# A change to a kernel

A Trainium2 kernel in raw Bass. Each change is traced through the code before it is run; then its result is given, and at the end why.

## The inputs

From the reference program:

~~~python
D_MODEL = 1024
BATCH = 1
SEQ = 512
DEPTH = 1
MEM_LEN = 256
HEAD_DIM = 64
CONV_CH = D_MODEL // 4
ATTN_HEADS = (3 * D_MODEL // 4) // HEAD_DIM
ATTN_WIDTH = ATTN_HEADS * HEAD_DIM
MIX_WIDTH = CONV_CH + ATTN_WIDTH
IN_WIDTH = 2 * CONV_CH + 3 * ATTN_WIDTH
CONV_KERNEL = 31
DILATED_BRANCHES = ((128, 1), (512, 4), (2048, 16))
ROPE_THETA = 10000.0
MEM_HEADS = 4
MEM_HEAD_DIM = D_MODEL // MEM_HEADS
N_GROUPS = 4
EXPERTS_PER_GROUP = 8
N_EXPERTS = N_GROUPS * EXPERTS_PER_GROUP
TOP_K = 2
EXPERT_FF = D_MODEL // 2
DISPATCH_BLOCK = 256
NORM_EPS = 1e-6
LN_EPS = 1e-5
N_HEADS_ATTN = 8
D_ATTN = N_HEADS_ATTN * HEAD_DIM
Q_BLOCK = 128
D_SSM = D_MODEL // 2
SSM_GROUP = 16
N_SSM_GROUPS = D_SSM // SSM_GROUP
SSM_STATE = 64
DT_MIN = 1e-3
DT_MAX = 1e-1
N_EXPERT_GROUPS = 4
N_EXPERTS_2 = N_EXPERT_GROUPS * EXPERTS_PER_GROUP
D_EXPERT = D_MODEL // 4
D_IN_PROJ = 3 * D_ATTN + N_HEADS_ATTN + D_SSM + 2 * D_MODEL
EPS = 1e-6
NEG_INF = -1e30
_drawn_inputs = setup_inputs
def setup_inputs(seed=0):
    out = dict(first_inputs(seed))
    for name, value in second_inputs(seed + 1).items():
        if name != "x":
            out[name + "_2"] = value
    return out
def setup_inputs(seed=0):
    import zlib
    import numpy as np
    out = dict(_drawn_inputs(seed))
    spreads = {}
    factors = {'xattn_norm_g': 4.065,
     'mem_norm_g': 3.891,
     'b_router': 5.224,
     'norm_mix_g_2': 3.472,
     'q_norm_g_2': 8.0,
     'k_norm_g_2': 6.496,
     'ssm_A_re_2': 64.0,
     'ssm_B_re_2': 3.155,
     'ssm_B_im_2': 3.254,
     'b_router_group_2': 28.421,
     'b_router_expert_2': 17.942,
     'b_group': 3.398,
     'norm_ffn_g_2': 5.241}
    for name, (base, spread) in spreads.items():
        noise = np.random.default_rng([zlib.crc32(name.encode()), seed]).standard_normal(out[name].shape)
        drawn = base * np.exp(spread * noise) if base else spread * noise
        out[name] = __import__('jax').numpy.asarray(drawn.astype(out[name].dtype))
    for name, factor in factors.items():
        out[name] = (out[name] * factor).astype(out[name].dtype)
    return out
~~~

## The kernel

This version passes the check below. Parts that the changes do not touch are left out, as marked.

~~~python
import math
from contextlib import ExitStack
import numpy as np
import concourse.bass as bass
from concourse import mybir
P = 128
F32 = mybir.dt.float32
I32 = mybir.dt.int32
ACT = mybir.ActivationFunctionType
ALU = mybir.AluOpType
AX = mybir.AxisListType.X
D = 1024
SEQ = 512
T = SEQ // P
KD = D // P
# ... lines 16 to 19 left out
HEADS = 12
AW = 768
IN1 = 2816
MEM_HEADS = 4
NE = 32
NG = 4
# ... lines 26 to 32 stand in the diff
SS = 16
NU = 4
CH = 128
RING = 4
EXPERT_RING = 6
WORK = 12288
# ... lines 39 to 45 left out
for _name, _w in [
    ("mix_g", KD), ("xattn_g", KD), ("mem_g", KD), ("moe_g", KD), ("conv_out_g", 2), ("attn_out_g", 6),
    ("dw_b", 2), ("dw_w", 2 * TAPS), ("mix2_g", KD), ("ffn2_g", KD), ("qn_g", 1), ("kn_g", 1),
# ... lines 49 to 67 left out
def shared_semaphores():
# ... lines 69 to 83 left out
    for family, tags in (("sum", (("g1", 24), ("m4", 12), ("r3", 8), ("q5", 8), ("r5", 8), ("u", 4), ("glu", 4),
# ... lines 85 to 87 left out
        for tag, n in tags:
            shared[f"{tag}_{family}"] = (f"dense_{family}", base)
            base += n
    for what, n in (("gexp", 1), ("gshift", 1), ("hmid", 16), ("logits", T), ("onehot", 1), ("ranks", 1), ("slots", 1),
                    ("table", 1), ("vexp", 1), ("vshift", 1), ("comb", 2 * T)):
        shared[f"{what}9"] = (f"{what}6", n)
    shared["wr9_in"] = ("wr6_in", 32)
    for j in range(4):
        shared[f"yg9_{j}"] = (f"yg6_{j}", 32)
    for slot in range(RING):
        shared[f"w_landed1_{slot}"] = (f"w_landed0_{slot}", 16 * 16 // RING)
# ... lines 99 to 104 stand in the diff
        def sb(name, shape, dt=F32):
# ... lines 106 to 111 stand in the diff
            return sems[name]
        def wait(eng, name, count):
            eng.wait_ge(S(name), SHARED.get(name, (name, 0))[1] + count)
        ps = es.enter_context(nc.psum_tensor("ps", [P, 8, 512], F32))
        ring = sb("ring", [P, EXPERT_RING, KD * 512])
        spare = ring[:, RING:EXPERT_RING, :].rearrange("p a n -> p (a n)")
        x = sb("x", [P, T, D])
        hT = sb("hT", [P, KD, SEQ])
        xn = sb("xn", [P, T, D])
        work = sb("work", [P, WORK])
        cols = sb("cols", [P, NCOL])
        rows = sb("rows", [P, NROW])
        ident = sb("ident", [P, P])
        junk = sb("junk", [P, D])
        junk2 = spare[:, 0:D]
# ... lines 127 to 147 left out
        def end_stage(name, eng):
            stage_n[name] += 1
            eng.drain().then_inc(S("stage_done"), 1)
            wait(eng, "stage_done", 4 * stage_n[name])
# ... lines 152 to 172 left out
        for nm, c0 in (("q", 0), ("k", 512), ("v", 1024)):
# ... lines 174 to 182 left out
        for i, (nm, w, c0, c1) in enumerate(chunks):
# ... lines 184 to 186 left out
        def weight(nm):
            _, _, slot, kt, w = place[nm]
            return ring[:, slot, 0:kt * w].rearrange("p (k n) -> p k n", k=kt)
        def arrived(pe, nm):
            part, j, slot, _, _ = place[nm]
            wait(pe, f"w_landed{int(part)}_{slot}", 16 * (j // RING + 1))
        def load_part(sp, part):
            for i, (nm, w, c0, c1) in enumerate(chunks):
                if (i >= n_first) != part:
                    continue
                _, j, slot, _, _ = place[nm]
                if j >= RING:
                    wait(sp, f"w_used{int(part)}", j - RING + 1)
                sp.dma_start(weight(nm), w[:, c0:c1].rearrange("(k p) n -> p k n", p=P)).then_inc(
# ... lines 201 to 203 left out
        def norm_act(tag, src, width, tiles, dst, gain, at=0, eps=EPS):
# ... lines 205 to 209 left out
        def transposed_act(tag, dst, gain, n=KD):
            for k in range(0, n, 2):
                wait(nc.scalar, tag + "_turned", k + 1)
                nc.scalar.activation(dst(k), ps[:, k, 0:dst(k).shape[-1]], ACT.Identity, scale=gain(k))
        def norm_dve(tag, src, width, tiles, mid, dst, gain, at=0, eps=EPS):
# ... lines 215 to 223 left out
        def transposed_dve(tag, dst, gain, n=KD):
            for k in range(1, n, 2):
                wait(nc.vector, tag + "_turned", k + 1)
                nc.vector.tensor_scalar(dst(k), ps[:, k, 0:dst(k).shape[-1]], gain(k), None, ALU.mult)
        def norm_pool(tag, tiles, at=0):
# ... lines 229 to 231 left out
        def norm_pe(tag, mid, tiles, n=KD):
            for k in range(n):
# ... lines 234 to 237 left out
                last.then_inc(S(tag + "_turned"), 1)
# ... lines 239 to 246 left out
        def residual_pe(tag, src, names, part):
            for n, nm in enumerate(names):
                arrived(nc.tensor, nm)
                for t in range(T):
                    last = accumulate(ps[:, n * T + t, :],
                                      [(src(k)[:, t * P:t * P + P], weight(nm)[:, k, :]) for k in range(KD)])
                    last.then_inc(S(tag + "_sum"), 1)
                wait(nc.tensor, tag + "_sum", T * (n + 1))
                nc.tensor.sem_inc(S(f"w_used{part}"), 1)
        def residual_dve(tag):
            for n in range(2):
                for t in range(T):
                    wait(nc.vector, tag + "_sum", n * T + t + 1)
# ... lines 260 to 274 left out
        posf, ang, turns = xn[:, 1, 0:SEQ], xn[:, 1, SEQ:D], xn[:, 2, 0:SEQ]
# ... lines 276 to 281 left out
            def L(i):
                link("dve", dve, i)
# ... lines 284 to 294 left out
        def stage1_pe(pe):
# ... lines 296 to 298 left out
            for g in range(16 + 2):
                if g < 16:
# ... lines 301 to 307 left out
                    wv = weight(f"in{f // 4}")
# ... lines 309 to 311 left out
                    if g in (3, 7, 11, 15):
                        wait(pe, "g1_sum", g + 1)
                        pe.sem_inc(S("w_used0"), 1)
                f = g - 2 - QK0
                if f >= 0:
                    wait(pe, "raw_ready", f + 1)
                    if f >= 2:
                        wait(pe, "swap_used", f - 1)
# ... lines 320 to 323 left out
            for c, w in ((4, 512), (5, 256)):
# ... lines 325 to 332 left out
                pe.sem_inc(S("w_used0"), 1)
            wait(pe, "conv_done", 2)
            wait(pe, "swap_used", 12)
# ... lines 336 to 339 left out
            last.then_inc(S("conv_turned"), 1)
            end_stage("pe", pe)
        def stage1_act(act):
# ... lines 343 to 346 left out
            wait(act, "angles", 1)
            nc.scalar.activation(sin_t, sin_t, ACT.Sin)
            nc.scalar.activation(cos_t, cos_t, ACT.Sin).then_inc(S("sines"), 1)
            for g in range(24):
# ... lines 351 to 356 left out
                elif g < 16:
                    f = g - 4
                    if f >= 2:
                        wait(act, "rot_c_ready", f - 1)
                        wait(act, "swapped", f - 1)
                    if g == 4:
                        wait(act, "g1_out", 4)
                    nc.scalar.copy(raw(f), ps[:, g % 6, :]).then_inc(S("raw_ready"), 1)
                    wait(act, "raw_ready", f + 1)
                    act.sem_inc(S("g1_out"), 1)
                else:
                    t, c = (g - 16) % T, (g - 16) // T
                    w = 512 if c == 0 else 256
                    nc.scalar.copy(v1[:, t, c * 512:c * 512 + w], ps[:, g % 6, 0:w]).then_inc(S("g1_out"), 1)
            wait(act, "conv_turned", 1)
            nc.scalar.copy(ctok[:, 0:2, :], ps[:, 6, :].rearrange("p (t n) -> p t n", t=2))
            nc.scalar.copy(ctok[:, 2:4, :], ps[:, 7, :].rearrange("p (t n) -> p t n", t=2)).then_inc(S("ctok_in"), 1)
# ... lines 374 to 378 left out
            def L(i):
                link("dve", dve, i)
# ... lines 381 to 421 left out
                dve.scalar_tensor_tensor(rot_c(f), raw(f), scale, cos_t, ALU.mult, ALU.mult).then_inc(S("rot_c_ready"), 1)
# ... lines 423 to 438 left out
            dve.tensor_scalar(st[:, 32:36], st[:, 24:28], 1.0 / CONV, LN_EPS, ALU.mult, ALU.add).then_inc(S("ln_var"), 1)
# ... lines 440 to 447 left out
            dve.tensor_scalar(st[:, 32:36], st[:, 24:28], 1.0 / CONV, EPS, ALU.mult, ALU.add).then_inc(S("ln_var"), 1)
# ... lines 449 to 454 left out
        def stage1_pool(pool):
            norm_pool("n1", T)
            end_stage("pool", pool)
            for f in range(12):
                wait(pool, "rot_c_ready", f + 1)
                wait(pool, "swap_used", f + 1)
                if f < 6:
                    for hh in range(2):
                        r = slice(64 * hh, 64 * hh + 64)
                        nc.gpsimd.tensor_tensor(q1[r, 2 * f + hh, :], big2[r, f % 2, 0:512], big2[r, f % 2, 512:1024],
                                                ALU.add).then_inc(S("rotated"), 1)
                else:
                    nc.gpsimd.tensor_tensor(k1[:, f - 6, :], rot_c(f), rot_s(f), ALU.add).then_inc(S("rotated"), 1)
                wait(pool, "rotated", ROT(f))
            for i in range(2):
                wait(pool, "ln_var", i + 1)
                nc.gpsimd.tensor_tensor(st[:, 36:40], st[:, 32:36], halves[:, 0:T], ALU.pow).then_inc(S("ln_rstd"), 1)
# ... lines 472 to 565 left out
        def mem_pe(pe):
            norm_pe("n4", lambda t: memn[:, t, :], MT)
            end_stage("pe", pe)
            for c in range(2):
# ... lines 570 to 576 left out
                pe.sem_inc(S("w_used0"), 1)
            for c in range(2):
# ... lines 579 to 586 left out
                pe.sem_inc(S("w_used0"), 1)
            end_stage("pe", pe)
        def mem_act(act):
            wait(act, "zeros", 1)
            act.dma_start(ymid.rearrange("(r p) n -> p r n", p=P),
                          zeros.unsqueeze(1).to_broadcast([P, NBLK * SLOT // P, D])).then_inc(S("ymid_zeroed"), 16)
# ... lines 593 to 595 left out
            for g in range(12):
                wait(act, "m4_sum", g + 1)
                if g < 8:
                    nc.scalar.copy(kx[:, g, :], ps[:, g, 0:MEM]).then_inc(S("m4_out"), 1)
                else:
                    c, t = (g - 8) // 2, g % 2
                    nc.scalar.copy(vx[:, t, c * 512:c * 512 + 512], ps[:, g - 8, :]).then_inc(S("m4_out"), 1)
# ... lines 603 to 616 left out
        def xattn_pe(pe):
            norm_pe("n5", xn_tile, T)
            end_stage("pe", pe)
            for c in range(2):
# ... lines 621 to 626 left out
                pe.sem_inc(S("w_used0"), 1)
# ... lines 628 to 654 left out
        def xattn_act(act):
# ... lines 656 to 661 left out
            for i in range(NX + 1):
# ... lines 663 to 668 left out
                if i >= 1 and i % T == 0:
                    h = i // T - 1
                    for e in range(2):
                        wait(act, "x5_pv", 2 * h + e + 1)
                        nc.scalar.copy(hT[:, 2 * h + e, :], ps[:, 4 + e, :]).then_inc(S("x5_out"), 1)
            end_stage("act", act)
            end_stage("act", act)
        def xattn_dve(dve):
# ... lines 677 to 679 left out
            for i in range(NX + 1):
                if i < NX:
                    wait(dve, "x5_scores", i + 1)
                    dve.tensor_reduce(rden[:, i:i + 1], ps[:, i % 2, 0:MEM], AX, ALU.max).then_inc(S("x5_rmax"), 1)
# ... lines 684 to 705 left out
        wr = A6.take(KD, NG + NE)
        E12 = A6.take(T, 2, NE)
        both = A6.take(T, NE)
        lg = A6.take(T, NG + NE)
        tmp_e = A6.take(T, NE)
        tmp_f = A6.take(T, NE)
        tg = A6.take(T, 8 * NG)
        cnt = A6.take(8, NE)
        Gb = A6.take(8, NTAB + 1)
        Bb = A6.take(8, NTAB)
        Ab = A6.take(8, SLOT)
        be_f = A6.take(NTAB, NE)
        dests = A6.take(8, 4)
# ... lines 719 to 727 stand in the diff
        hmid = nc.dram_tensor("hmid", [SEQ, D], F32).ap()
        ymid = nc.dram_tensor("ymid", [NBLK * SLOT, D], F32).ap()
        def moe_route_pe(pe, m):
            norm_pe(f"n{m}", xn_tile, T)
            end_stage("pe", pe)
            wait(pe, f"wr{m}_in", 32)
            for t in range(T):
                last = accumulate(ps[:, t, 0:NG + NE], [(hT[:, k, t * P:t * P + P], wr[:, k, :]) for k in range(KD)])
                last.then_inc(S(f"logits{m}"), 1)
            wait(pe, f"onehot{m}", 1)
            for t in range(T):
                last = accumulate(ps[:, 4, t * NE:t * NE + NE],
                                  [(ones[:, :], both[:, u, :]) for u in range(t)] + [(tri[:, :], both[:, t, :])])
            accumulate(ps[:, 5, 0:NE], [(ones[:, :], both[:, u, :]) for u in range(T)]).then_inc(S(f"ranks{m}"), 1)
            wait(pe, f"slots{m}", 1)
            accumulate(ps[0:SLOT, 6, 0:NTAB], [(Ab[:, c, :], Bb[:, c, :]) for c in range(8)]).then_inc(S(f"table{m}"), 1)
            end_stage("pe", pe)
        def moe_route_act(act, m, gain):
            norm_act(f"n{m}", x_tile, D, T, hT_tile, gains(gain))
            wait(act, f"n{m}_xn", T)
            act.dma_start(hmid.rearrange("(t p) n -> p t n", p=P), xn[:, :, :]).then_inc(S(f"hmid{m}"), 16)
# ... lines 749 to 753 left out
            wait(act, f"hmid{m}", 16)
            end_stage("act", act)
        def moe_route_dve(dve, m, gain, bias):
            def L(i):
                link("dve", dve, i)
# ... lines 759 to 791 left out
            dve.sem_inc(S(f"vshift{m}"), 1)
# ... lines 793 to 815 left out
            L(dve.tensor_tensor(Gb[:, :, :], dests[:, :, 0:1].to_broadcast(sh(NTAB + 1)),
                                row("iota_blk").unsqueeze(1).to_broadcast(sh(NTAB + 1)), ALU.is_ge))
            L(dve.tensor_tensor(Bb[:, :, :], Gb[:, :, 0:NTAB], Gb[:, :, 1:NTAB + 1], ALU.subtract))
            L(dve.tensor_reduce(dests[:, :, 1:2], Gb[:, :, 1:NTAB + 1], AX, ALU.add))
            L(dve.scalar_tensor_tensor(dests[:, :, 2], dests[:, :, 1], -float(SLOT), dests[:, :, 0], ALU.mult, ALU.add))
            L(dve.tensor_tensor(Ab[:, :, :], dests[:, :, 2:3].to_broadcast(sh(SLOT)),
                                row("iota_slot").unsqueeze(1).to_broadcast(sh(SLOT)), ALU.is_equal))
# ... lines 823 to 826 left out
            bshape = [1, NTAB, NE]
            L(dve.tensor_scalar(Gb[0:1, 0, 0:NTAB], row("iota_blk")[0:1, 0:NTAB], 1.0 / SLOT, None, ALU.mult))
            L(dve.tensor_tensor(be_f[0:1, :, :], Gb[0:1, 0, 0:NTAB].unsqueeze(2).to_broadcast(bshape),
                                cnt[0:1, 2, :].unsqueeze(1).to_broadcast(bshape), ALU.is_ge))
            L(dve.tensor_reduce(Gb[0:1, 1, 0:NTAB].unsqueeze(2), be_f[0:1, :, :], AX, ALU.add))
# ... lines 832 to 837 stand in the diff
        def moe_route_pool(pool, m, wg, wre):
            pool.dma_start(wr[:, :, 0:NG], wg.rearrange("(k p) n -> p k n", p=P)).then_inc(S(f"wr{m}_in"), 16)
            pool.dma_start(wr[:, :, NG:NG + NE], wre.rearrange("(k p) n -> p k n", p=P)).then_inc(S(f"wr{m}_in"), 16)
# ... lines 841 to 922 stand in the diff
                                  ).then_inc(S(f"xT{m}_ready"), 1)
# ... lines 924 to 986 stand in the diff
                if j >= 4:
                    wait(pool, f"comb{m}", j - 3)
                pool.indirect_dma_start(out=yg(j), out_offset=None, in_=ymid,
                                        in_offset=bass.IndirectOffsetOnAxis(ap=dest_i[:, j:j + 1], axis=0)
                                        ).then_inc(S(f"yg{m}_{j % 4}"), 16)
            end_stage("pool", pool)
        def combine_dve(dve, m):
            for j in range(8):
                t = j // 2
                wait(dve, f"yg{m}_{j % 4}", 16 * (j // 4 + 1))
# ... lines 997 to 1027 left out
        def final_act(act):
            wait(act, "yfree", 1)
            act.dma_start(final_g, a["final_norm_g"].unsqueeze(0).to_broadcast([P, D])).then_inc(S("fg_in"), 16)
# ... lines 1031 to 1037 left out
        def final_dve(dve):
            dve.sem_inc(S("yfree"), 1)
            wait(dve, "nf_sumsq", T)
            dve.tensor_scalar(st[:, 8:12], st[:, 0:4], 1.0 / D, EPS, ALU.mult, ALU.add).then_inc(S("nf_var"), 1)
# ... lines 1042 to 1054 left out
        def s5_prep_pe(pe):
# ... lines 1056 to 1060 left out
            pe.sem_inc(S("w_used1"), 1)
            wait(pe, "wf_in", 16)
            accumulate(ps[0:H2, 4, :], [(wfv[:, k, :], hT[:, k, :]) for k in range(KD)]).then_inc(S("f_sum"), 1)
# ... lines 1064 to 1079 left out
        def s5_prep_dve(dve):
            def L(i):
                link("dve", dve, i)
# ... lines 1083 to 1086 left out
            dve.sem_inc(S("sp_ra"), 1)
            L(dve.tensor_tensor(sc[:, 2, :], ai, sc[:, 0, :], ALU.mult))
            sin_cos_dve(dve, sc[:, 2, :], sc[:, 4, :], sc[:, 5, :], sc[:, 6, :], True)
            dve.sem_inc(S("sp_ang"), 1)
# ... lines 1091 to 1096 left out
            turn = wk_(4096, SS, CH)
# ... lines 1098 to 1108 left out
            dve.sem_inc(S("sp_tab"), 1)
# ... lines 1110 to 1141 left out
        def s5_pe(pe):
            for q in range(NU):
                wait(pe, "s5_padded", q + 1)
# ... lines 1145 to 1151 left out
                wait(pe, "s5_mats", q + 1)
                for j in range(4):
                    n = 4 * q + j
                    if n >= 2:
                        wait(pe, "s5_in_read", n - 1)
# ... lines 1157 to 1159 left out
                    last.then_inc(S("s5_in"), 1)
# ... lines 1161 to 1167 left out
        def s5_act(act):
            for q in range(NU):
# ... lines 1170 to 1177 left out
                for c in range(2):
                    for j in range(4):
                        for h in range(2):
                            g = 2 * j + h
                            nc.scalar.activation(BP[:, 4 * c + j, g * 16:g * 16 + 16],
                                                 Bbar[:, c, (4 * q + j) * 16:(4 * q + j) * 16 + 16], ACT.Identity,
                                                 scale=col("half", h)).then_inc(S("s5_pad_steps"), 1)
                            nc.scalar.activation(CP[:, 4 * c + j, h * 64:h * 64 + 64], Cn[:, c, :], ACT.Identity,
                                                 scale=col("group_of", g)).then_inc(S("s5_pad_steps"), 1)
                wait(act, "s5_pad_steps", 32 * (q + 1))
                act.sem_inc(S("s5_padded"), 1)
# ... lines 1189 to 1191 left out
                for h in range(2):
                    nc.scalar.copy(BT[:, 4 * h:4 * h + 4, :], ps[:, h, :].rearrange("p (a b) -> p a b", a=4)).then_inc(
                        S("s5_mat_steps"), 1)
                    nc.scalar.copy(CT[:, 4 * h:4 * h + 4, :], ps[:, 2 + h, :].rearrange("p (a b) -> p a b", a=4)
                                   ).then_inc(S("s5_mat_steps"), 1)
                wait(act, "s5_mat_steps", 4 * (q + 1))
                act.sem_inc(S("s5_mats"), 1)
            end_stage("act", act)
        def s5_dve(dve):
            def L(i):
                link("dve", dve, i)
            v4 = lambda v: v.rearrange("p (c t) -> p c t", t=CH)
            k = 0
            for q in range(NU):
                if q:
                    wait(dve, "s5_y", q)
                for j in range(4):
# ... lines 1209 to 1212 left out
                    wait(dve, "s5_in", s + 1)
                    if k >= 2:
                        wait(dve, "s5_added", 2 * (k - 1))
                    pb = prod[k % 2]
                    for o, (l, r) in enumerate(((re, C), (im, Sn), (im, C), (re, Sn))):
                        ins = dve.tensor_tensor(v4(pb[o]), l, r, ALU.mult).then_inc(S("s5_prod"), 1)
                    wait(dve, "s5_prod", 4 * (k + 1))
                    dve.sem_inc(S("s5_in_read"), 1)
                    k += 1
                wait(dve, "s5_added", 2 * k)
# ... lines 1223 to 1241 left out
                for j in range(4):
# ... lines 1243 to 1245 left out
                    wait(dve, "s5_added", 2 * (k - 1))
# ... lines 1247 to 1249 left out
                        dve.tensor_tensor(v4(pb[o]), l, r, ALU.mult).then_inc(S("s5_prod"), 1)
# ... lines 1251 to 1294 left out
            def L(i):
                link("dve", dve, i)
# ... lines 1297 to 1319 left out
        def fox_in_pe(pe):
            for c, nm in enumerate(("q", "k", "v")):
# ... lines 1322 to 1329 left out
                pe.sem_inc(S("w_used1"), 1)
# ... lines 1331 to 1337 left out
        def fox_in_act(act):
# ... lines 1339 to 1343 left out
            for g in range(12):
                wait(act, "fox_sum", g + 1)
                if g < 8:
# ... lines 1347 to 1350 left out
                    nc.scalar.copy(qk[:, g, :], ps[:, g, :]).then_inc(S("fox_out"), 1)
                else:
                    nc.scalar.copy(v2[:, g - 8, :], ps[:, g - 8, :]).then_inc(S("fox_out"), 1)
# ... lines 1354 to 1363 left out
        def fox_place(eng, i):
            for h in range(2):
                r = slice(64 * h, 64 * h + 64)
                dst = q2[r, 2 * i + h, :] if i < 4 else k2[r, i - 4, :]
# ... lines 1368 to 1374 left out
            def L(i):
                link("dve", dve, i)
# ... lines 1377 to 1413 left out
        def fox_pe(pe):
            wait(pe, "causal_in", 16)
            for i in range(N2 + 2):
                if i < N2:
# ... lines 1418 to 1423 left out
                    nc.tensor.matmul(ps[:, i % 2, n - P:n], ident[:, :], causal, start=False, stop=True).then_inc(
# ... lines 1425 to 1497 left out
        def mix2_pe(pe):
            for f in range(KD):
                c, i = f // 4, f % 4
                for b, (nm, src, kt) in enumerate((("ga", hT, KD), ("gs", hT, KD), ("pa", oT, 4), ("ps", ysT, 4))):
# ... lines 1502 to 1508 left out
                    accumulate(ps[:, 4 * (f % 2) + b, :], [(weight(f"{nm}{c}")[:, k, i * P:i * P + P], src[:, k, :])
                                                           for k in range(kt)]).then_inc(S("mx_sum"), 1)
                if i == 3:
                    wait(pe, "mx_sum", 4 * (f + 1))
                    pe.sem_inc(S("w_used1"), 4)
# ... lines 1514 to 1548 left out
        def _(sp):
            sp.dma_start(x[:, :, :], a["x"][0].rearrange("(t p) n -> p t n", p=P)).then_inc(S("x_in"), 16)
            for dst, src in ((cols[:, :], a["cols"]), (rows[:, :], a["rows"].to_broadcast([P, NROW])),
                             (ident[:, :], a["ident"]), (mask1[:, :], a["mask1"]),
                             (tri[:, :], a["tri"]), (tokid[:, :], a["tokid"]),
                             (posi[:, :], a["positions"].unsqueeze(0).to_broadcast([P, SEQ]))):
                sp.dma_start(dst, src).then_inc(S("par_in"), 16)
            wait(sp, "stage_done", 4)
# ... lines 1557 to 1567 stand in the diff
        @block.tensor
        def _(pe):
            wait(pe, "par_in", 16 * 7)
            stage1_pe(pe)
            attn1_pe(pe)
            mem_pe(pe)
            mix_pe(pe)
            residual_pe("r3", lambda k: hT[:, k, :], ["w_out0", "w_out1"], 0)
# ... lines 1576 to 1582 stand in the diff
            end_stage("pe", pe)
            s5_prep_pe(pe)
            s5_pe(pe)
            glu_pe(pe)
            fox_in_pe(pe)
# ... lines 1588 to 1594 stand in the diff
            stage1_act(act)
            act.dma_start(memx, a["mem"][0].rearrange("(t p) n -> p t n", p=P)).then_inc(S("mem_in"), 16)
            attn1_act(act)
            mem_act(act)
            norm_act("nm", o1, AW, T, lambda k: hT[:, k, :], mix_gain)
            end_stage("act", act)
# ... lines 1601 to 1607 stand in the diff
            s5_act(act)
            glu_act(act)
            fox_in_act(act)
# ... lines 1611 to 1617 stand in the diff
            stage1_dve(dve)
            attn1_dve(dve)
            mem_dve(dve)
            norm_dve("nm", o1, AW, T, o1, lambda k: hT[:, k, :], mix_gain)
            end_stage("dve", dve)
            residual_dve("r3")
# ... lines 1624 to 1630 stand in the diff
            s5_dve(dve)
            glu_dve(dve)
            fox_in_dve(dve)
# ... lines 1634 to 1640 stand in the diff
        def _(pool):
            nc.gpsimd.memset(ones[:, :], 1.0)
            stage1_pool(pool)
            end_stage("pool", pool)
            mem_pool(pool)
            norm_pool("nm", T)
# ... lines 1647 to 1740 left out
~~~

## The check

Each version is built for the chip and then run in the instruction-level simulator with its race detector on. The run must end, and the outputs must be finite and agree with the reference within bounds. A version can fail by a data race, a semaphore race, a deadlock, NaN or inf, wrong values, a read of memory that it has not written, or a refusal by the build. The simulator fills memory that was never written with NaN and refuses most reads of bytes that still belong to an earlier tile.

## Change 1, to the kernel above

~~~diff
--- before.py
+++ after.py
@@ -26,7 +26,7 @@
 EG = NE // NG
 SLOT = 64
 NBLK = 48
-NTAB = NBLK + 2
+NTAB = NBLK + 4
 FF1 = 512
 FF2 = 256
 H2 = 8
@@ -99,6 +99,21 @@
     shared["w_used1"] = ("w_used0", 16)
     return shared
 SHARED = shared_semaphores()
+def recycled_semaphores():
+    names = [f"{a}6{b}" for a in ("h", "xT", "hT", "silu", "tokcol", "y", "xg", "up", "down")
+             for b in {"h": ("_sum", "_ready", "_turned"), "xT": ("_turned", "_ready"), "hT": ("_ready",),
+                       "silu": ("",), "tokcol": ("",), "xg": ("_0", "_1", "_2", "_3"), "up": ("_0", "_1"),
+                       "down": ("_0", "_1"),
+                       "y": ("_ready", "_sum0", "_sum1", "_store0", "_store1", "_store2", "_store3")}[a]]
+    taken = {name.replace("6", "9"): name for name in names}
+    later = ("up9_2", "up9_3", "down9_2", "down9_3", "y9_sum2", "y9_sum3", "s5_added", "s5_in", "s5_in_read",
+             "s5_mat_steps", "s5_mats", "s5_pad_steps", "s5_padded", "s5_prod")
+    earlier = ("raw_ready", "rot_c_ready", "swapped", "swap_used", "rotated", "conv_tap", "conv_turned", "conv_done",
+               "ln_var", "ln_rstd", "ln_sig", "ln_done", "angles", "sines")
+    assert len(later) == len(earlier)
+    taken.update(zip(later, earlier))
+    return taken
+RECYCLED = recycled_semaphores()
 def build(nc, a, out):
     es = ExitStack()
     with es:
@@ -106,6 +121,7 @@
             return es.enter_context(nc.sbuf_tensor(name, shape, dt))
         sems = {}
         def S(name):
+            name = RECYCLED.get(name, name)
             name = SHARED.get(name, (name, 0))[0]
             if name not in sems:
                 sems[name] = es.enter_context(nc.semaphore(name))
@@ -719,9 +735,9 @@
         gates = sb("gates", [P, 8])
         dest_i = sb("dest_i", [P, 8], I32)
         rowtok = sb("rowtok", [SLOT, NTAB], I32)
-        tokcol = sb("tokcol", [SLOT, 2], I32)
+        tokcol = sb("tokcol", [SLOT, 4], I32)
         blk_e = sb("blk_e", [1, NTAB + 2], I32)
-        n_blk = sb("n_blk", [1, 2], I32)
+        n_blk = sb("n_blk", [1, 4], I32)
         tri = sb("tri", [P, P])
         ones = sb("ones", [P, P])
         tokid = sb("tokid", [P, T])
@@ -832,6 +848,11 @@
             L(dve.tensor_scalar(Gb[0:1, 1, 0:NTAB], Gb[0:1, 1, 0:NTAB], float(NE - 1), None, ALU.min))
             L(dve.tensor_copy(blk_e[0:1, 0:NTAB], Gb[0:1, 1, 0:NTAB]))
             L(dve.tensor_copy(n_blk[0:1, 0:1], cnt[0:1, 2, NE - 1:NE]))
+            for c in range(2):
+                turn = Gb[0:1, 3 + c, 0:NBLK // 4]
+                L(dve.tensor_scalar(turn, Gb[0:1, 0, 2 * c:NBLK:4], cnt[0:1, 2, NE - 1:NE], None, ALU.is_lt))
+                L(dve.tensor_reduce(Gb[0:1, 2, c:c + 1], turn, AX, ALU.add))
+            L(dve.tensor_copy(n_blk[0:1, 1:3], Gb[0:1, 2, 0:2]))
             wait(dve, f"table{m}", 1)
             L(dve.tensor_copy(rowtok[:, :], ps[0:SLOT, 6, 0:NTAB]))
             end_stage("dve", dve)
@@ -841,82 +862,103 @@
             norm_pool(f"n{m}", T)
             end_stage("pool", pool)
             end_stage("pool", pool)
-        xg = work[:, 2 * D:4 * D].rearrange("p (a n) -> p a n", a=2)
-        yb = work[:, 4 * D:6 * D].rearrange("p (a n) -> p a n", a=2)
+        xg = work[:, 0:4 * D].rearrange("p (a n) -> p a n", a=4)
+        yb = work[:, 4 * D:6 * D].rearrange("p (a n) -> p a n", a=4)
         xTb = work[:, 6 * D:7 * D].rearrange("p (a k s) -> p a k s", a=2, k=KD)
         hb = work[:, 7 * D:8 * D].rearrange("p (a n) -> p a n", a=2)
         gb = work[:, 8 * D:9 * D].rearrange("p (a n) -> p a n", a=2)
         hTb = work[:, 9 * D:10 * D].rearrange("p (a k s) -> p a k s", a=2, k=8)
         def step(eng):
             eng.sem_inc(S("steps"), 1)
-        def moe_pe(pe, m, ff):
+        def expert_views(ff, places, g):
+            size = EXPERT_RING * KD * 512 // places
+            wv = ring[:, :, :].rearrange("p a n -> p (a n)")[:, g * size:(g + 1) * size]
+            return (wv[:, 0:KD * ff].rearrange("p (k n) -> p k n", k=KD),
+                    wv[:, KD * ff:2 * KD * ff].rearrange("p (k n) -> p k n", k=KD),
+                    wv[:, 2 * KD * ff:2 * KD * ff + ff // P * D].rearrange("p (k n) -> p k n", n=D))
+        def moe_pe(pe, m, ff, places):
             hw = ff // 2
             nch = hw // P
             nb = pe.value_load(n_blk[0:1, 0:1], min_val=0, max_val=NBLK)
-            def turn_x(b, p):
-                wait(pe, f"xg{m}_{p}", b)
+            def turn_x(landed, q):
+                pe.wait_ge(S(f"xg{m}_{q}"), landed)
                 step(pe)
                 for k in range(KD):
-                    last = nc.tensor.transpose(ps[:, 4, k * SLOT:k * SLOT + SLOT], xg[0:SLOT, p, k * P:k * P + P],
+                    last = nc.tensor.transpose(ps[:, 4, k * SLOT:k * SLOT + SLOT], xg[0:SLOT, q, k * P:k * P + P],
                                                ident[0:SLOT, 0:SLOT])
                 last.then_inc(S(f"xT{m}_turned"), 1)
-            for p in range(2):
-                pe.sem_inc(S(f"y{m}_sum{p}"), 1)
+            for g in range(places):
+                pe.sem_inc(S(f"y{m}_sum{g}"), 1)
+            pe.sem_inc(S(f"h{m}_sum"), 2 * places)
             turn_x(16, 0)
-            with pe.Fori(0, NBLK // 2) as i:
-                with pe.If(i * 2 < nb):
-                    for p in range(2):
-                        b = i * 2 + p
-                        wv = ring[:, 3 * p:3 * p + 3, :].rearrange("p a n -> p (a n)")
-                        w1 = wv[:, 0:KD * ff].rearrange("p (k n) -> p k n", k=KD)
-                        w3 = wv[:, KD * ff:2 * KD * ff].rearrange("p (k n) -> p k n", k=KD)
-                        w2 = wv[:, 2 * KD * ff:2 * KD * ff + ff // P * D].rearrange("p (k n) -> p k n", n=D)
-                        wait(pe, f"we{m}_{p}", i * 48 + 48)
-                        wait(pe, f"xT{m}_ready", b + 1)
-                        wait(pe, f"h{m}_ready", b + 1)
-                        for w, bank in ((w1, 0), (w3, 1)):
-                            for k in range(KD):
-                                for hf in range(2):
-                                    last = nc.tensor.matmul(ps[64 * hf:64 * hf + 64, bank, 0:hw], xTb[:, p, k, :],
-                                                            w[:, k, hf * hw:hf * hw + hw],
-                                                            start=k == 0, stop=k == KD - 1)
-                            last.then_inc(S(f"h{m}_sum"), 1)
-                        turn_x(i * 16 + 16 * (p + 1) , 1 - p)
-                        wait(pe, f"h{m}_ready", b + 2)
-                        wait(pe, f"hT{m}_ready", b + 1)
-                        for c in range(nch):
-                            last = nc.tensor.transpose(ps[:, 5, c * P:c * P + P], hb[:, p, c * P:c * P + P], ident[:, :])
-                        last.then_inc(S(f"h{m}_turned"), 1)
-                        wait(pe, f"hT{m}_ready", b + 2)
-                        wait(pe, f"y{m}_ready", b + 1)
-                        for c in range(2 * nch):
+            with pe.Fori(0, NBLK // 4) as i:
+                for q in range(4):
+                    b, p, g = i * 4 + q, q % 2, q % places
+                    use = i * (4 // places) + q // places
+                    if p == 0:
+                        pair = pe.If(b < nb)
+                        pair.__enter__()
+                    w1, w3, w2 = expert_views(ff, places, g)
+                    pe.wait_ge(S(f"up{m}_{g}"), use * 32 + 32)
+                    pe.wait_ge(S(f"xT{m}_ready"), b + 1)
+                    pe.wait_ge(S(f"h{m}_ready"), b + 1)
+                    for w, bank in ((w1, 0), (w3, 1)):
+                        for k in range(KD):
                             for hf in range(2):
-                                last = nc.tensor.matmul(ps[64 * hf:64 * hf + 64, 6, :],
-                                                        hTb[:, p, (c % nch) * 2 + c // nch, :],
-                                                        w2[:, c, hf * 512:hf * 512 + 512],
-                                                        start=c == 0, stop=c == 2 * nch - 1)
-                        last.then_inc(S(f"y{m}_sum{p}"), 1)
-            end_stage("pe", pe)
-        def moe_act(act, m, ff):
+                                last = nc.tensor.matmul(ps[64 * hf:64 * hf + 64, bank, 0:hw], xTb[:, p, k, :],
+                                                        w[:, k, hf * hw:hf * hw + hw],
+                                                        start=k == 0, stop=k == KD - 1)
+                        last.then_inc(S(f"h{m}_sum"), 1)
+                    turn_x(i * 16 + (16 if q < 3 else 32), (q + 1) % 4)
+                    pe.wait_ge(S(f"h{m}_ready"), b + 2)
+                    pe.wait_ge(S(f"hT{m}_ready"), b + 1)
+                    for c in range(nch):
+                        last = nc.tensor.transpose(ps[:, 5, c * P:c * P + P], hb[:, p, c * P:c * P + P], ident[:, :])
+                    last.then_inc(S(f"h{m}_turned"), 1)
+                    pe.wait_ge(S(f"down{m}_{g}"), use * 16 + 16)
+                    pe.wait_ge(S(f"hT{m}_ready"), b + 2)
+                    pe.wait_ge(S(f"y{m}_ready"), b + 1)
+                    for c in range(2 * nch):
+                        for hf in range(2):
+                            last = nc.tensor.matmul(ps[64 * hf:64 * hf + 64, 6, :],
+                                                    hTb[:, p, (c % nch) * 2 + c // nch, :],
+                                                    w2[:, c, hf * 512:hf * 512 + 512],
+                                                    start=c == 0, stop=c == 2 * nch - 1)
+                    last.then_inc(S(f"y{m}_sum{g}"), 1)
+                    if p == 1:
+                        pair.__exit__(None, None, None)
+            end_stage("pe", pe)
+        def moe_act(act, m, ff, places):
             hw = ff // 2
             nb = act.value_load(n_blk[0:1, 0:1], min_val=0, max_val=NBLK)
             act.sem_inc(S(f"y{m}_ready"), 1)
-            with act.Fori(0, NBLK // 2) as i:
-                with act.If(i * 2 < nb):
-                    for p in range(2):
-                        b = i * 2 + p
-                        wait(act, f"h{m}_sum", b * 2 + 1)
-                        nc.scalar.activation(gb[:, p, 0:hw], ps[:, 0, 0:hw], ACT.Silu).then_inc(S(f"silu{m}"), 1)
-                        wait(act, f"y{m}_sum{p}", i + 2)
-                        wait(act, f"y{m}_stored", i * 16 + 16)
-                        nc.scalar.copy(yb[:, p, 0:512], ps[:, 6, :]).then_inc(S(f"y{m}_ready"), 1)
-            end_stage("act", act)
-        def moe_dve(dve, m, ff, gain):
+            for q in range(4):
+                act.sem_inc(S(f"y{m}_store{q}"), 32)
+            with act.Fori(0, NBLK // 4) as i:
+                for q in range(4):
+                    b, p, g = i * 4 + q, q % 2, q % places
+                    use = i * (4 // places) + q // places
+                    if p == 0:
+                        pair = act.If(b < nb)
+                        pair.__enter__()
+                    act.wait_ge(S(f"h{m}_sum"), b * 2 + 2 * places + 1)
+                    nc.scalar.activation(gb[:, p, 0:hw], ps[:, 0, 0:hw], ACT.Silu).then_inc(S(f"silu{m}"), 1)
+                    act.wait_ge(S(f"y{m}_sum{g}"), use + 2)
+                    act.wait_ge(S(f"y{m}_store{q}"), i * 32 + 32)
+                    nc.scalar.copy(yb[:, q, :], ps[:, 6, :]).then_inc(S(f"y{m}_ready"), 1)
+                    act.wait_ge(S(f"y{m}_ready"), b + 2)
+                    for hf in range(2):
+                        act.dma_start(ymid[bass.ds(b * SLOT, SLOT), hf * 512:hf * 512 + 512],
+                                      yb[64 * hf:64 * hf + 64, q, :]).then_inc(S(f"y{m}_store{q}"), 16)
+                    if p == 1:
+                        pair.__exit__(None, None, None)
+            end_stage("act", act)
+        def moe_dve(dve, m, ff, gain, places):
             hw = ff // 2
             nch = hw // P
             nb = dve.value_load(n_blk[0:1, 0:1], min_val=0, max_val=NBLK)
             def take_x(n, p):
-                wait(dve, f"xT{m}_turned", n + 1)
+                dve.wait_ge(S(f"xT{m}_turned"), n + 1)
                 g0 = COLS[gain][0]
                 dve.tensor_tensor(xTb[:, p, :, :], ps[:, 4, :].rearrange("p (k s) -> p k s", k=KD),
                                   cols[:, g0:g0 + KD].unsqueeze(2).to_broadcast([P, KD, SLOT]), ALU.mult
@@ -924,63 +966,73 @@
             dve.sem_inc(S(f"h{m}_ready"), 1)
             dve.sem_inc(S(f"hT{m}_ready"), 1)
             take_x(0, 0)
-            with dve.Fori(0, NBLK // 2) as i:
-                with dve.If(i * 2 < nb):
-                    for p in range(2):
-                        b = i * 2 + p
-                        wait(dve, f"silu{m}", b + 1)
-                        wait(dve, f"h{m}_sum", b * 2 + 2)
-                        dve.tensor_tensor(hb[:, p, 0:hw], gb[:, p, 0:hw], ps[:, 1, 0:hw], ALU.mult).then_inc(
-                            S(f"h{m}_ready"), 1)
-                        take_x(b + 1, 1 - p)
-                        wait(dve, f"h{m}_turned", b + 1)
-                        dve.tensor_copy(hTb[:, p, 0:2 * nch, :],
-                                        ps[:, 5, 0:nch * P].rearrange("p (c s) -> p c s", s=SLOT)).then_inc(
-                            S(f"hT{m}_ready"), 1)
+            with dve.Fori(0, NBLK // 4) as i:
+                for q in range(4):
+                    b, p = i * 4 + q, q % 2
+                    if p == 0:
+                        pair = dve.If(b < nb)
+                        pair.__enter__()
+                    dve.wait_ge(S(f"silu{m}"), b + 1)
+                    dve.wait_ge(S(f"h{m}_sum"), b * 2 + 2 * places + 2)
+                    dve.tensor_tensor(hb[:, p, 0:hw], gb[:, p, 0:hw], ps[:, 1, 0:hw], ALU.mult).then_inc(
+                        S(f"h{m}_ready"), 1)
+                    take_x(b + 1, 1 - p)
+                    dve.wait_ge(S(f"h{m}_turned"), b + 1)
+                    dve.tensor_copy(hTb[:, p, 0:2 * nch, :],
+                                    ps[:, 5, 0:nch * P].rearrange("p (c s) -> p c s", s=SLOT)).then_inc(
+                        S(f"hT{m}_ready"), 1)
+                    if p == 1:
+                        pair.__exit__(None, None, None)
             end_stage("dve", dve)
         def moe_pool(pool, m):
-            wait(pool, "ymid_zeroed", 16)
+            pool.wait_ge(S("ymid_zeroed"), 16)
             nb = pool.value_load(n_blk[0:1, 0:1], min_val=0, max_val=NBLK)
-            def gather(b, p, n):
-                nc.gpsimd.tensor_copy(tokcol[:, p:p + 1], rowtok[:, bass.ds(b, 1)]).then_inc(S(f"tokcol{m}"), 1)
-                wait(pool, f"tokcol{m}", n + 1)
+            turns = [pool.value_load(n_blk[0:1, 1 + c:2 + c], min_val=4, max_val=NBLK // 4) for c in range(2)]
+            def gather(b, q, n):
+                nc.gpsimd.tensor_copy(tokcol[:, q:q + 1], rowtok[:, bass.ds(b, 1)]).then_inc(S(f"tokcol{m}"), 1)
+                pool.wait_ge(S(f"tokcol{m}"), n + 1)
                 step(pool)
-                pool.indirect_dma_start(out=xg[0:SLOT, p, :], out_offset=None, in_=hmid,
-                                        in_offset=bass.IndirectOffsetOnAxis(ap=tokcol[:, p:p + 1], axis=0)
-                                        ).then_inc(S(f"xg{m}_{p}"), 16)
-            pool.sem_inc(S(f"y{m}_stored"), 16)
-            gather(0, 0, 0)
-            gather(1, 1, 1)
-            with pool.Fori(0, NBLK // 2) as i:
-                with pool.If(i * 2 < nb):
-                    for p in range(2):
-                        b = i * 2 + p
-                        wait(pool, f"xg{m}_{p}", i * 16 + 16)
-                        wait(pool, f"xT{m}_turned", b + 1)
-                        gather(b + 2, p, b + 2)
-                        wait(pool, f"y{m}_ready", b + 2)
-                        for hf in range(2):
-                            pool.dma_start(ymid[bass.ds(b * SLOT, SLOT), hf * 512:hf * 512 + 512],
-                                           yb[64 * hf:64 * hf + 64, p, 0:512]).then_inc(S(f"y{m}_store{p}"), 16)
-                        wait(pool, f"y{m}_store{p}", i * 32 + 32)
-                        if p == 1:
-                            pool.sem_inc(S(f"y{m}_stored"), 16)
-                            wait(pool, f"xg{m}_0", i * 16 + 32)
-                            wait(pool, f"xg{m}_1", i * 16 + 32)
-            end_stage("pool", pool)
-        def moe_sp(sp, m, wa, wb, wc, ff):
+                pool.indirect_dma_start(out=xg[0:SLOT, q, :], out_offset=None, in_=hmid,
+                                        in_offset=bass.IndirectOffsetOnAxis(ap=tokcol[:, q:q + 1], axis=0)
+                                        ).then_inc(S(f"xg{m}_{q}"), 16)
+            for q in range(4):
+                gather(q, q, q)
+            with pool.Fori(0, NBLK // 4) as i:
+                for q in range(4):
+                    b, p = i * 4 + q, q % 2
+                    if p == 0:
+                        pair = pool.If(b < nb)
+                        pair.__enter__()
+                    pool.wait_ge(S(f"xg{m}_{q}"), i * 16 + 16)
+                    pool.wait_ge(S(f"xT{m}_turned"), b + 1)
+                    gather(b + 4, q, b + 4)
+                    if p == 1:
+                        pair.__exit__(None, None, None)
+            for q in range(4):
+                pool.wait_ge(S(f"y{m}_store{q}"), turns[q // 2] * 32 + 32)
+                pool.wait_ge(S(f"xg{m}_{q}"), turns[q // 2] * 16 + 16)
+            step(pool)
+            end_stage("pool", pool)
+        def moe_sp(sp, m, wa, wb, wc, ff, places):
             nb = sp.value_load(n_blk[0:1, 0:1], min_val=0, max_val=NBLK)
-            with sp.Fori(0, NBLK // 2) as i:
-                with sp.If(i * 2 < nb):
-                    for p in range(2):
-                        b = i * 2 + p
-                        e = sp.value_load(blk_e[0:1, bass.ds(b, 1)], min_val=0, max_val=NE - 1)
-                        wv = ring[:, 3 * p:3 * p + 3, :].rearrange("p a n -> p (a n)")
-                        wait(sp, f"y{m}_sum{p}", i + 1)
-                        for w, c0, kt, n in ((wa, 0, KD, ff), (wb, KD * ff, KD, ff), (wc, 2 * KD * ff, ff // P, D)):
-                            sp.dma_start(wv[:, c0:c0 + kt * n].rearrange("p (k n) -> p k n", k=kt),
-                                         w[0, bass.ds(e, 1)].rearrange("o (k p) n -> p (o k) n", p=P)
-                                         ).then_inc(S(f"we{m}_{p}"), 16)
+            with sp.Fori(0, NBLK // 4) as i:
+                for q in range(4):
+                    b, p, g = i * 4 + q, q % 2, q % places
+                    use = i * (4 // places) + q // places
+                    if p == 0:
+                        pair = sp.If(b < nb)
+                        pair.__enter__()
+                    e = sp.value_load(blk_e[0:1, bass.ds(b, 1)], min_val=0, max_val=NE - 1)
+                    views = expert_views(ff, places, g)
+                    sp.wait_ge(S(f"h{m}_sum"), b * 2 + 2)
+                    for w, dst in ((wa, views[0]), (wb, views[1])):
+                        sp.dma_start(dst, w[0, bass.ds(e, 1)].rearrange("o (k p) n -> p (o k) n", p=P)
+                                     ).then_inc(S(f"up{m}_{g}"), 16)
+                    sp.wait_ge(S(f"y{m}_sum{g}"), use + 1)
+                    sp.dma_start(views[2], wc[0, bass.ds(e, 1)].rearrange("o (k p) n -> p (o k) n", p=P)
+                                 ).then_inc(S(f"down{m}_{g}"), 16)
+                    if p == 1:
+                        pair.__exit__(None, None, None)
         yg = lambda j: work[:, (j % 4) * D:(j % 4) * D + D]
         def combine_pool(pool, m):
             for j in range(8):
@@ -1557,11 +1609,11 @@
             sp.dma_start(perm, a["perm"]).then_inc(S("perm_in"), 16)
             load_part(sp, False)
             wait(sp, "stage_done", 4 * STAGES_TO_MOE1)
-            moe_sp(sp, 6, a["w1"], a["w3"], a["w2"], FF1)
+            moe_sp(sp, 6, a["w1"], a["w3"], a["w2"], FF1, 2)
             wait(sp, "stage_done", 4 * STAGES_TO_PART2)
             load_part(sp, True)
             wait(sp, "stage_done", 4 * STAGES_TO_MOE2)
-            moe_sp(sp, 9, a["w_expert_gate_2"], a["w_expert_up_2"], a["w_expert_down_2"], FF2)
+            moe_sp(sp, 9, a["w_expert_gate_2"], a["w_expert_up_2"], a["w_expert_down_2"], FF2, 4)
             wait(sp, "final", 1)
             sp.dma_start(out[0].rearrange("(t p) n -> p t n", p=P), x[:, :, :]).then_inc(S("out_stored"), 16)
             wait(sp, "out_stored", 16)
@@ -1576,7 +1628,9 @@
             end_stage("pe", pe)
             xattn_pe(pe)
             moe_route_pe(pe, 6)
-            moe_pe(pe, 6, FF1)
+            moe_pe(pe, 6, FF1, 2)
+            for name in sorted(RECYCLED.values()):
+                pe.sem_clear(S(name))
             end_stage("pe", pe)
             end_stage("pe", pe)
             norm_pe("n7", xn_tile, T)
@@ -1588,7 +1642,7 @@
             fox_pe(pe)
             mix2_pe(pe)
             moe_route_pe(pe, 9)
-            moe_pe(pe, 9, FF2)
+            moe_pe(pe, 9, FF2, 4)
             end_stage("pe", pe)
         @block.scalar
         def _(act):
@@ -1601,7 +1655,7 @@
             end_stage("act", act)
             xattn_act(act)
             moe_route_act(act, 6, "moe_g")
-            moe_act(act, 6, FF1)
+            moe_act(act, 6, FF1, 2)
             end_stage("act", act)
             final_act(act)
             s5_prep_act(act)
@@ -1611,7 +1665,7 @@
             fox_act(act)
             mix2_act(act)
             moe_route_act(act, 9, "ffn2_g")
-            moe_act(act, 9, FF2)
+            moe_act(act, 9, FF2, 4)
             end_stage("act", act)
         @block.vector
         def _(dve):
@@ -1624,7 +1678,7 @@
             end_stage("dve", dve)
             xattn_dve(dve)
             moe_route_dve(dve, 6, "moe_g", "route_b1")
-            moe_dve(dve, 6, FF1, "moe_g")
+            moe_dve(dve, 6, FF1, "moe_g", 2)
             combine_dve(dve, 6)
             final_dve(dve)
             s5_prep_dve(dve)
@@ -1634,7 +1688,7 @@
             fox_dve(dve)
             mix2_dve(dve)
             moe_route_dve(dve, 9, "ffn2_g", "route_b2")
-            moe_dve(dve, 9, FF2, "ffn2_g")
+            moe_dve(dve, 9, FF2, "ffn2_g", 4)
             combine_dve(dve, 9)
             dve.sem_inc(S("final"), 1)
         @block.gpsimd
~~~

### Trace

1. The diff, in order.
 - `NTAB` goes from 50 to 52. This widens `Gb`, `Bb`, `be_f`, `rowtok`, `blk_e` and the table matmul in bank 6.
 - `RECYCLED` maps MoE-9 names to their MoE-6 names, and 14 later names onto 14 stage-1 names. `S` applies it.
 - `tokcol` and `n_blk` become 4 wide.
 - The route DVE writes two trip counts to `n_blk[1:3]`.
 - `xg` becomes 4 buffers at `work[0:4D]`. `yb` becomes 4 of 512.
 - `expert_views` cuts the ring into 2 or 4 places.
 - All five MoE bodies run 12 trips of 4 blocks. `we` splits into `up` and `down`. The stores move from Pool to ACT.
 - PE clears the recycled semaphores after MoE 6.

2. Views. The ring holds 6·8·512 = 24576 elements per partition. With 2 places the size is 12288, and FF1 = 512 needs 4096+4096+4·1024 = 12288. With 4 places the size is 6144, and FF2 = 256 needs 2048+2048+2048 = 6144. Both fit exactly. `yb` is 2048/4 = 512 columns and takes bank 6's 512. SBUF growth is a few dozen bytes.

3. Trip counts. Is `turn` the right length and value? `Gb[0:1, 0, 2*c:NBLK:4]` gives 0,4..44 or 2,6..46, which is 12 entries and matches `NBLK // 4`. Row 0 has already been scaled to block numbers. The count of entries below nb equals the number of executed pairs with first block 4i+2c. Rows 2, 3 and 4 of `Gb` lie within 8, and each operation passes through `L`. The 512 tokens with top 2 give 1024 entries, so there are at least 16 and at most 47 blocks. Hence turns lie in 4..12, which agrees with `min_val=4`.

4. Table width. The gather reaches b+4 = 51 at b = 47, and `rowtok` has columns 0..51. `iota_blk` must now hold 53 entries. Its declaration and the host array are left out, so the width cannot be confirmed from printed lines. Bank 6 takes 52 columns easily.

5. Gather chain. The first four gathers put `xg_q` at 16 and `tokcol` at 4. PE runs `turn_x(16, 0)`, so turned = 1.
 - Block 0: PE waits for `xg_1` ≥ 16. Pool waits for turned ≥ 1, then gathers block 4 into q = 0, with `tokcol` wait 5.
 - Block 3: `turn_x(32, 0)` needs the gather of block 4, already issued by Pool at block 0.
 - Block 22 (i = 5, q = 2): `turn_x(96, 3)` needs 16 plus five refills. Those are the refills of trips 0..4, giving 96.
 Can a later gather satisfy an earlier wait? The next gather into q waits for PE's transpose of that buffer, and the count 16 is the full DMA increment. `tokcol[q]` is rewritten only after `xg_q` has landed.

6. Weights. For m = 6, `h6_sum` starts at 4. SP waits 2 for b = 0, 4 for b = 1, and 6 for b = 2, which is 4 plus block 0's two increments: w1 and w3 of place 0 are finished. For m = 9 the start is 8, and b = 4 waits 10, again block 0. The last pair of a full run, b = 46 with 2 places, waits 94 = 4+2·45, so blocks 0..44 are done.
 `down` waits for `y_sum{g}` ≥ use+1, with the initial 1 covering use 0. PE waits for `up` at use·32+32 and `down` at use·16+16. The next DMA on either counter is issued only after PE's matmuls, so no partial increments mix.
 Does SP stall PE in a circle? For block 2, SP needs h of block 0 and then y of block 0. Neither needs a weight SP still owes. The cycle does not exist.

7. PSUM. Silu waits for h_sum ≥ 2b+2·places+1 and the DVE product for +2, matching PE's order w1 then w3. PE rewrites banks 0 and 1 only after `h_ready` ≥ b+1, that is, the product of block b−1, which itself follows `silu`. Bank 4 is rewritten after `xT_ready` ≥ b+1. Bank 5 waits for `hT_ready` ≥ b+1. Bank 6 waits for `y_ready` ≥ b+1, the ACT copy of b−1. No engine pair meets in a bank.

8. Stores on ACT. `y_store{q}` starts at 32. Trip i waits i·32+32 before rewriting `yb[:, q]`, so both earlier stores have fully landed. `act.wait_ge(S(f"y{m}_ready"), b + 2)` waits for the copy itself before the DMA reads, which covers the engine-to-DMA hazard. Each store reads 64 partitions into 64 DRAM rows.
 The Trainium skill warns that a DMA semaphore must be zero at first use. Here 32 is added first, and `hmid9` in the passing code also starts its second use nonzero through `SHARED`. The waits include that 32, so the simulated counts hold.
 Do the stores follow the zeroing of `ymid`? They depend on PE, on the gather, and on Pool's `ymid_zeroed` wait. That wait bypasses `wait` and its offset. The printed `SHARED` entries do not include the name.

9. Pool's tail. `y_store` ends at 32+32·turns and `xg_q` at 16+16·turns, exactly what is awaited, for each q//2. At nb = 17 the pairs starting at 0,2,..,16 run: turns[0] = 5 and turns[1] = 4. Final waits are 192 and 160, and 96 and 80. Each is reached. Then `end_stage` lets the combine gathers reuse `work[0:4D]`.

10. `work[0:2D]` is new to `xg` in this phase. Could route tables live there? `A6`'s region is left out. The MoE bodies read `rowtok`, `n_blk`, `blk_e`, `tokcol` and `cols`, all separate tensors, and the route ends with `end_stage("dve", dve)` before any gather. `yg` already claims the same columns straight after, so nothing there can outlive the MoE. `zeros`, wherever it lies, has been read before the gather, by the `ymid_zeroed` wait.

11. Clearing. Is every increment and wait on a recycled name before the clear? PE clears after `moe_pe`'s `end_stage`, which collects drains from PE, ACT, DVE and Pool.
 SP is outside the four. Its waits on `h6_sum` and `y6_sum` precede its DMAs, whose completions PE awaited, so SP is ordered. DMA increments on `up`, `down`, `xg` and `y_store` have all been awaited in full by steps 6 and 9. DVE's last surplus `xT_ready` precedes its stage end.
 Next uses come after PE's following `end_stage("pe", pe)`, which the other engines also pass. SP waits for `STAGES_TO_MOE2`.

12. Name pairing. `later` has 6+8 = 14 names, and `earlier` has 14. s5 waits use counts from zero, and the clear gives zero. `wait` for an `s5_*` name adds the offset of the original name, with no printed entry for it. The stage-1 names appear only in stage-1 code among printed lines. Whether a left-out part-2 line uses `sines` or `angles` cannot be seen.

13. Control. `pair.__enter__()` at p = 0 and `__exit__` at p = 1 bracket the same two blocks on all five streams, on the same `b < nb`. Every engine therefore skips equally. Stage counts are unchanged: each MoE body of PE, ACT, DVE and Pool still ends one stage.

14. Weighing. No printed line yields a race, a cycle or a wrong count. The riskiest new access is the reuse of cleared semaphores, with SP outside the stage barrier; it is closed by PE's waits on `up` and `down` plus Pool's final waits. What remains open is the unseen width of `iota_blk` and left-out uses of recycled names. The forecast is a pass.

Verdict before the run: it passes the check (chance of passing: 77 in 100).

### Result

The version failed with a semaphore race.

~~~text
SemaphoreRace: Pool (I-8646) drains, which waits for semaphore $153 xg6_2 to reach 288, the software DGE's count for the DMAs it queued on it, but the semaphore is at 144 after being decremented or cleared without a dma_reset: on hardware Pool is still waiting (dma_reset the semaphore before clearing it).
~~~

## Trying a fix

The message says that Pool's drain waits for `xg6_2` to reach 288, the software DGE's count of the DMAs queued on it, while the semaphore reads 144 after a clear. `gather` queues those DMAs from Pool with `pool.indirect_dma_start`. One MoE leaves 16+16·turns, at most 208, so 288 needs both passes; 144 fits eight turns in each. `RECYCLED` turns `xg9_2` into `xg6_2`, and `pe.sem_clear(S(name))` zeroes the semaphore between them, but not the DGE's own count. Step 11 asked only whether increments had landed. The name list that includes `"xg"` sets it off. The repair must keep Pool's DMA semaphores uncleared. A fixed `SHARED` offset cannot serve, since turns vary; so `xg9_0` to `xg9_3` get their own semaphores. `up`, `down` and `y_store` DMAs come from SP and ACT.

~~~diff
--- before.py
+++ after.py
@@ -101,7 +101,7 @@
 SHARED = shared_semaphores()
 def recycled_semaphores():
-    names = [f"{a}6{b}" for a in ("h", "xT", "hT", "silu", "tokcol", "y", "xg", "up", "down")
+    names = [f"{a}6{b}" for a in ("h", "xT", "hT", "silu", "tokcol", "y", "up", "down")
              for b in {"h": ("_sum", "_ready", "_turned"), "xT": ("_turned", "_ready"), "hT": ("_ready",),
-                       "silu": ("",), "tokcol": ("",), "xg": ("_0", "_1", "_2", "_3"), "up": ("_0", "_1"),
+                       "silu": ("",), "tokcol": ("",), "up": ("_0", "_1"),
                        "down": ("_0", "_1"),
                        "y": ("_ready", "_sum0", "_sum1", "_store0", "_store1", "_store2", "_store3")}[a]]
~~~

All four `xg6` semaphores now stay uncleared, and MoE 9 counts its gathers from zero on four new ones, so the software DGE's count and each semaphore agree. The new cost is four semaphores; the printed recycling of the other MoE and `s5` names saves more than that against the passing kernel, so the semaphores should suffice. The remaining risk is a later fault, such as a cleared SP or ACT DMA semaphore or values in MoE 9. Chance of passing: 81 in 100.

The patched version passed the check.

The run confirms that, with `xg9_0` to `xg9_3` on semaphores of their own, the refusal is gone, and that four more semaphores fit; the patched version was not run on a chip. It still clears `up`, `down` and `y_store`, whose DMAs come from SP and ACT, and the check did not refuse those clears. The patch cures the fault and gives up four reuses. "must keep Pool's DMA semaphores uncleared" is too strong: the message itself offers "dma_reset the semaphore before clearing it". "Step 11 asked only whether increments had landed" is also too narrow: step 11 checked the waits before the clear and the uses after it as well, and left out the software DGE's own count.

## Why change 1 failed

The rule comes from the message: a Pool drain can wait for the count that the software DGE has accumulated on a semaphore, and a clear without a `dma_reset` does not lower that count. Before the change the two MoEs gathered on differently named semaphores, though left-out entries of `SHARED` could have joined them, and no printed line cleared either set. The kernel's own wait in `moe_pool` is met by the second MoE's gathers alone, while the drain wants those of both.

The drain is likely that of `end_stage("pool", pool)` closing the second MoE. The message does not say why Pool's drains between the clear and that point were not refused. It says that on hardware Pool would still be waiting, which is a hang (not run).

The trace in hindsight. Step 11 went wrong. It closed the clear with "DMA increments on `up`, `down`, `xg` and `y_store` have all been awaited in full". That shows only that no increment is in flight when PE clears. It took the semaphore's value to be the only count kept, and treated queues issued by SP, ACT and Pool alike. Step 14 named the cleared semaphores as the riskiest place, then closed them by the same waits.

The printed code showed the difference: among the recycled names, in the printed lines, only `xg` is incremented by a DMA issued on Pool, and `end_stage` drains Pool after the clear with no `dma_reset` printed at it.

Step 8 is weak too. `hmid9` is a second use of a semaphore that began at zero, so it is no example against the Trainium skill's rule, on its DMA page, that a DMA's semaphore must be 0 at its first DMA use. `y_store` does start at 32; the patched version keeps that, and its simulator pass does not settle the chip.

To carry over. When a change clears or decrements semaphores for reuse, list which ones are incremented by DMAs that Pool issues through the software DGE. By this checker's message those need a `dma_reset` before the clear or decrement, even when every increment has been awaited; leaving them uncleared, as the patch does, also avoids the fault.
